# A change to a kernel

A Trainium2 kernel in Tile for eight cores. Each change is traced through the code before it is run; then its result is given, and at the end why.

## The reference

~~~python
import jax, jax.numpy as jnp
from jax import lax
import numpy as np
D_MODEL = 1024
BATCH = 1
SEQ = 256
DEPTH = 1
CHUNK = 64
N_META = 16
POOL_WIDTH = 512
POOL_WINDOWS = (2, 4, 8, 16)
POOL_GROUPS = len(POOL_WINDOWS)
POOL_GROUP_DIM = POOL_WIDTH // POOL_GROUPS
POOL_OUT_DIM = D_MODEL // POOL_GROUPS
CONV_WIDTH = 512
CONV_KERNEL = 31
N_BRANCHES = 2
IN_COLS = POOL_WIDTH + 2 * CONV_WIDTH + N_BRANCHES * D_MODEL
N_EXPERTS = 32
TOP_K = 4
D_EXPERT = D_MODEL
SWIGLU_LIMIT = 7.0
SWIGLU_ALPHA = 1.702
MOE_BLOCK = 256
RMS_EPS = 1e-5
LN_EPS = 1e-5
kernel_name = "hybrid_pool_conformerconv_moe_block"
def rmsnorm(x, g):
    xf = x.astype(jnp.float32)
    y = xf * lax.rsqrt(jnp.mean(xf * xf, axis=-1, keepdims=True) + RMS_EPS)
    return (y * g.astype(jnp.float32)).astype(x.dtype)
def pool_mixer(u, w_grp, scale):
    b, l, _ = u.shape
    uf = u.astype(jnp.float32)
    cs = jnp.cumsum(uf, axis=1)
    t = jnp.arange(1, l + 1, dtype=jnp.float32)[None, :, None]
    outs = []
    for g, w in enumerate(POOL_WINDOWS):
        c = cs[..., g * POOL_GROUP_DIM:(g + 1) * POOL_GROUP_DIM]
        c_prev = jnp.pad(c, ((0, 0), (w, 0), (0, 0)))[:, :l]
        mean = (c - c_prev) / jnp.minimum(t, float(w))
        outs.append(mean - uf[..., g * POOL_GROUP_DIM:(g + 1) * POOL_GROUP_DIM])
    d = jnp.stack(outs, axis=2).astype(u.dtype)
    y = jnp.einsum('blgc,gcd->blgd', d, w_grp).reshape(b, l, D_MODEL)
    return y * scale
def conformer_conv(v, gt, k_dw, b_dw, ln_g, ln_b, w_pw2, b_pw2):
    a = v * jax.nn.sigmoid(gt)
    c = lax.conv_general_dilated(
        a, k_dw[:, None, :], window_strides=(1,),
        padding=[(CONV_KERNEL - 1, 0)],
        dimension_numbers=('NWC', 'WIO', 'NWC'),
        feature_group_count=CONV_WIDTH) + b_dw
    cf = c.astype(jnp.float32)
    mu = jnp.mean(cf, axis=-1, keepdims=True)
    var = jnp.mean(jnp.square(cf - mu), axis=-1, keepdims=True)
    cn = ((cf - mu) * lax.rsqrt(var + LN_EPS) * ln_g.astype(jnp.float32)
          + ln_b.astype(jnp.float32)).astype(v.dtype)
    return jax.nn.silu(cn) @ w_pw2 + b_pw2
def moe_ffn(h, router_w, router_b, w_gu, b_gu, w_dn, b_dn):
    n_tok = h.shape[0]
    logits = h.astype(jnp.float32) @ router_w.astype(jnp.float32) + router_b.astype(jnp.float32)
    top_v, top_i = lax.top_k(logits, TOP_K)
    gates = jax.nn.softmax(top_v, axis=-1)
    n_assign = n_tok * TOP_K
    e_flat = top_i.reshape(-1)
    tok_flat = jnp.arange(n_assign, dtype=jnp.int32) // TOP_K
    g_flat = gates.reshape(-1)
    order = jnp.argsort(e_flat)
    se, stok, sg = e_flat[order], tok_flat[order], g_flat[order]
    counts = jnp.bincount(e_flat, length=N_EXPERTS)
    padded = (counts + MOE_BLOCK - 1) // MOE_BLOCK * MOE_BLOCK
    start = jnp.cumsum(counts) - counts
    pend = jnp.cumsum(padded)
    pstart = pend - padded
    dest = pstart[se] + jnp.arange(n_assign, dtype=jnp.int32) - start[se]
    n_blocks = -(-n_assign // MOE_BLOCK) + N_EXPERTS
    n_slots = n_blocks * MOE_BLOCK
    slot_tok = jnp.zeros((n_slots,), jnp.int32).at[dest].set(stok)
    slot_g = jnp.zeros((n_slots,), jnp.float32).at[dest].set(sg)
    block_e = jnp.minimum(
        jnp.searchsorted(pend, jnp.arange(n_blocks, dtype=pend.dtype) * MOE_BLOCK, side='right'),
        N_EXPERTS - 1)
    def expert_block(args):
        idx, gw, e = args
        xb = h[idx]
        gu = xb @ w_gu[e] + b_gu[e]
        gate, up = gu[:, :D_EXPERT], gu[:, D_EXPERT:]
        gate = jnp.minimum(gate, SWIGLU_LIMIT)
        up = jnp.clip(up, -SWIGLU_LIMIT, SWIGLU_LIMIT)
        act = (up + 1.0) * (gate * jax.nn.sigmoid(gate * SWIGLU_ALPHA))
        y = act @ w_dn[e] + b_dn[e]
        return y * gw[:, None].astype(y.dtype)
    y = lax.map(expert_block, (slot_tok.reshape(n_blocks, MOE_BLOCK),
                               slot_g.reshape(n_blocks, MOE_BLOCK), block_e))
    return jax.ops.segment_sum(y.reshape(n_slots, D_MODEL), slot_tok, num_segments=n_tok)
def setup_float32(seed: int = 0) -> dict:
    key = jax.random.key(0)
    ks = jax.random.split(key, 24)
    f32 = jnp.float32
    n = lambda k, s, sc: jax.random.normal(k, s, f32) * sc
    L_ = DEPTH
    return {
        "x": n(ks[0], (BATCH, SEQ, D_MODEL), 1.0),
        "meta_tokens": n(ks[1], (N_META, D_MODEL), 1.0),
        "norm_mix_g": 1.0 + n(ks[2], (L_, D_MODEL), 0.05),
        "w_in": n(ks[3], (L_, D_MODEL, IN_COLS), D_MODEL ** -0.5),
        "b_in": n(ks[4], (L_, IN_COLS), 0.02),
        "w_pool_grp": n(ks[5], (L_, POOL_GROUPS, POOL_GROUP_DIM, POOL_OUT_DIM), POOL_GROUP_DIM ** -0.5),
        "pool_scale": 1.0 + n(ks[6], (L_, D_MODEL), 0.1),
        "w_dwconv": n(ks[7], (L_, CONV_KERNEL, CONV_WIDTH), CONV_KERNEL ** -0.5),
        "b_dwconv": n(ks[8], (L_, CONV_WIDTH), 0.02),
        "conv_ln_g": 1.0 + n(ks[9], (L_, CONV_WIDTH), 0.05),
        "conv_ln_b": n(ks[10], (L_, CONV_WIDTH), 0.02),
        "w_pw2": n(ks[11], (L_, CONV_WIDTH, D_MODEL), CONV_WIDTH ** -0.5),
        "b_pw2": n(ks[12], (L_, D_MODEL), 0.02),
        "w_out": n(ks[13], (L_, D_MODEL, D_MODEL), D_MODEL ** -0.5),
        "norm_ffn_g": 1.0 + n(ks[14], (L_, D_MODEL), 0.05),
        "router_w": n(ks[15], (L_, D_MODEL, N_EXPERTS), D_MODEL ** -0.5),
        "router_b": n(ks[16], (L_, N_EXPERTS), 0.01),
        "w_gate_up": n(ks[17], (L_, N_EXPERTS, D_MODEL, 2 * D_EXPERT), D_MODEL ** -0.5),
        "b_gate_up": n(ks[18], (L_, N_EXPERTS, 2 * D_EXPERT), 0.02),
        "w_down": n(ks[19], (L_, N_EXPERTS, D_EXPERT, D_MODEL), D_EXPERT ** -0.5),
        "b_down": n(ks[20], (L_, N_EXPERTS, D_MODEL), 0.02),
        "norm_final_g": 1.0 + n(ks[21], (D_MODEL,), 0.05),
    }
def reference_float32(x, meta_tokens, norm_mix_g, w_in, b_in, w_pool_grp, pool_scale,
              w_dwconv, b_dwconv, conv_ln_g, conv_ln_b, w_pw2, b_pw2, w_out,
              norm_ffn_g, router_w, router_b, w_gate_up, b_gate_up, w_down, b_down,
              norm_final_g):
    bsz, seq, d = x.shape
    meta = jnp.broadcast_to(meta_tokens[None].astype(x.dtype), (bsz, N_META, d))
    h = jnp.concatenate([meta, x], axis=1)
    length = seq + N_META
    c0 = POOL_WIDTH
    c1 = c0 + CONV_WIDTH
    c2 = c1 + CONV_WIDTH
    c3 = c2 + D_MODEL
    for l in range(DEPTH):
        xn = rmsnorm(h, norm_mix_g[l])
        proj = xn @ w_in[l] + b_in[l]
        u = proj[..., :c0]
        v = proj[..., c0:c1]
        gt = proj[..., c1:c2]
        g_a = proj[..., c2:c3]
        g_b = proj[..., c3:]
        y_a = pool_mixer(u, w_pool_grp[l], pool_scale[l])
        y_b = conformer_conv(v, gt, w_dwconv[l], b_dwconv[l], conv_ln_g[l], conv_ln_b[l],
                             w_pw2[l], b_pw2[l])
        mixed = jax.nn.sigmoid(g_a) * y_a + jax.nn.sigmoid(g_b) * y_b
        h = h + mixed @ w_out[l]
        hn = rmsnorm(h, norm_ffn_g[l]).reshape(bsz * length, d)
        h = h + moe_ffn(hn, router_w[l], router_b[l], w_gate_up[l], b_gate_up[l],
                        w_down[l], b_down[l]).reshape(bsz, length, d)
    h = rmsnorm(h, norm_final_g)
    return h[:, N_META:]
_drawn_inputs = setup_float32
def setup_float32(seed=0):
    import zlib
    import numpy as np
    out = dict(_drawn_inputs(seed))
    spreads = {}
    factors = {'b_gate_up': 5.768, 'b_down': 6.568}
    for name, (base, spread) in spreads.items():
        noise = np.random.default_rng([zlib.crc32(name.encode()), seed]).standard_normal(out[name].shape)
        drawn = base * np.exp(spread * noise) if base else spread * noise
        out[name] = __import__('jax').numpy.asarray(drawn.astype(out[name].dtype))
    for name, factor in factors.items():
        out[name] = (out[name] * factor).astype(out[name].dtype)
    return out
def setup_inputs():
    return {k: jnp.asarray(v).astype(jnp.bfloat16) for k, v in setup_float32(0).items()}
def reference(**inputs):
    out = reference_float32(**{k: v.astype(jnp.float32) for k, v in inputs.items()})
    return jax.tree.map(lambda v: v.astype(jnp.bfloat16), out)
~~~

## The kernel

This version passes the check below. Parts that the changes do not touch are left out, as marked.

~~~python
import concourse.bass as bass
from concourse import mybir
BF = mybir.dt.bfloat16
F32 = mybir.dt.float32
HF = mybir.dt.float16
ALU = mybir.AluOpType
ACT = mybir.ActivationFunctionType
AX = mybir.AxisListType
C8 = ("core_a", "core_b", "hbm")
RG = [list(range(8))]
D = 1024
NM = 16
L = 272
NE = 4
CAP = 64
EPS = 1e-5
def input_shard_spec():
    return {
        "w_pool_grp": (None, ("core_a", "core_b"), None, "hbm"),
        "pool_scale": (None, C8),
        "w_dwconv": (None, None, C8),
        "b_dwconv": (None, C8),
        "w_pw2": (None, None, C8),
        "b_pw2": (None, C8),
        "w_out": (None, C8, None),
        "w_gate_up": (None, C8, None, None),
        "b_gate_up": (None, C8, None),
        "w_down": (None, C8, None, None),
        "b_down": (None, C8, None),
    }
def kernel(tc, ins, outs):
# ... lines 32 to 34 left out
    def sync_dep(later, earlier, why):
        tc.add_manual_dep(
            later.ins, earlier.ins.name,
            mybir.DependencyInfo(mybir.DependencyClass.Sync, mybir.DependencyReason.DATA),
            reason=why)
    def after(later, earlier):
        tc.add_manual_dep(
            later.ins, earlier.ins.name,
            mybir.DependencyInfo(mybir.DependencyClass.NoSync, mybir.DependencyReason.DATA),
            reason="issue order")
    import contextlib
    with contextlib.ExitStack() as st:
        cst = st.enter_context(tc.tile_pool(name="cst", bufs=1))
        wp = st.enter_context(tc.tile_pool(name="wp", bufs=2))
        wpc = st.enter_context(tc.tile_pool(name="wpc", bufs=1))
        est = contextlib.ExitStack()
        sb = est.enter_context(tc.tile_pool(name="sb", bufs=1))
        c_all = cst.tile([128, 8, 128], HF, name="c_all")
        recv1 = cst.tile([128, 2048], HF, name="recv1")
        hn_all = cst.tile([128, 8, 256], HF, name="hn_all")
        g_all = cst.tile([128, 2, 32], F32, name="g_all")
        recv2 = cst.tile([128, 2048], HF, name="recv2")
        o_all = cst.tile([128, 8, 256], BF, name="o_all")
        ones = cst.tile([128, 128], BF, name="ones")
        nc.vector.memset(ones[:], 1.0)
        ident = cst.tile([128, 128], BF, name="ident")
        nc.gpsimd.affine_select(ident[:], ones[:], pattern=[[-1, 128]], base=0, channel_multiplier=1,
                                compare_op=ALU.is_equal, fill=0.0)
        identh = cst.tile([128, 128], HF, name="identh")
        nc.vector.tensor_copy(identh[:], ident[:])
        tri = cst.tile([128, 128], BF, name="tri")
        nc.gpsimd.affine_select(tri[:], ones[:], pattern=[[1, 128]], base=0, channel_multiplier=-1,
                                compare_op=ALU.is_gt, fill=0.0)
        iota1 = cst.tile([128, CAP], F32, name="iota1")
        nc.gpsimd.iota(iota1[:], pattern=[[1, CAP]], base=1, channel_multiplier=0,
                       allow_small_or_imprecise_dtypes=True)
        nhalf = cst.tile([128, 4], F32, name="nhalf")
        nc.vector.memset(nhalf[:], -0.5)
        eps1 = cst.tile([128, 1], F32, name="eps1")
        nc.vector.memset(eps1[:], EPS)
        warm = cst.tile([128, 4], F32, name="warm")
        nc.scalar.activation(warm[:], nhalf[:], ACT.Sigmoid)
        xt = [sb.tile([128, D], BF, name=f"x{i}") for i in range(2)]
        xm = sb.tile([NM, D], BF, name="xm")
        w_in = sb.tile([128, 8, 512], BF, name="w_in")
        wi = ins["w_in"][0].rearrange("(k p) n -> p k n", p=128)
        rows = sb.tile([64, 128], BF, name="rows")
        b5 = sb.tile([1, 512], BF, name="b5")
        grp = pid // 2
        nc.sync.dma_start(out=xt[0][:], in_=ins["x"][0, 0:128, :])
        nc.sync.dma_start(out=xt[1][:], in_=ins["x"][0, 128:256, :])
        nc.sync.dma_start(out=xm[:], in_=ins["meta_tokens"][:, :])
        nc.sync.dma_start(out=w_in[:, :, 128:192], in_=wi[:, :, bass.ds(512 + pid * 64, 64)])
        nc.sync.dma_start(out=w_in[:, :, 192:256], in_=wi[:, :, bass.ds(1024 + pid * 64, 64)])
        nc.sync.dma_start(out=w_in[:, :, 0:128], in_=wi[:, :, bass.ds(grp * 128, 128)])
        nc.sync.dma_start(out=w_in[:, :, 256:384], in_=wi[:, :, bass.ds(1536 + pid * 128, 128)])
        nc.sync.dma_start(out=w_in[:, :, 384:512], in_=wi[:, :, bass.ds(2560 + pid * 128, 128)])
        nc.vector.memset(rows[:], 0.0)
        nc.scalar.dma_start(out=rows[0:8, :], in_=ins["norm_mix_g"][0].rearrange("(r c) -> r c", c=128))
# ... lines 94 to 104 left out
        bdw = sb.tile([1, 64], BF, name="bdw")
        nc.gpsimd.dma_start(out=bdw[:], in_=ins["b_dwconv"][:, :])
        w_pool = sb.tile([128, 128], BF, name="w_pool")
# ... lines 108 to 112 left out
        def load_gu(e, pool):
            g_l = []
            for k in range(8):
                t_ = pool.tile([128, 2048], BF, name=f"gu{k}", tag=f"gu{k}")
                g_l.append(t_)
                i_ = nc.sync.dma_start(out=t_[:], in_=wgu[0, e, k * 128:(k + 1) * 128, :])
                if len(prev) >= 3:
                    sync_dep(i_, prev[-3], "pace")
                prev.append(i_)
            gu_t.append(g_l)
        def load_dn(e, pool):
            d_l = []
            for k in range(4):
                t_ = pool.tile([128, 2048], BF, name=f"dn{k}", tag=f"dn{k}")
# ... lines 127 to 132 left out
                d_l.append(t_)
                for a in (slice(0, 4), slice(4, 8)) if (e, k) == (NE - 1, 3) else (slice(None),):
                    i_ = nc.sync.dma_start(out=t_[:, a], in_=src[:, a])
                    sync_dep(i_, prev[-3], "pace")
                    prev.append(i_)
# ... lines 138 to 142 left out
        sel = cst.tile([128, 2, 32], HF, name="sel")
        nc.vector.memset(sel[:], 0.0)
        for t in range(2):
            with nc.allow_low_precision("0/1 sums"):
                nc.vector.tensor_reduce(out=sel[:, t, t * 16:(t + 1) * 16],
                                        in_=ident[:].rearrange("p (r j) -> p j r", r=8), axis=AX.X, op=ALU.add)
        identf = cst.tile([128, 128], F32, name="identf")
        nc.vector.tensor_copy(identf[:], ident[:])
        m4 = cst.tile([128, 128], F32, name="m4")
        id32 = cst.tile([128, 32], F32, name="id32")
        nc.vector.tensor_reduce(out=id32[:], in_=ident[:].rearrange("p (q j) -> p j q", q=4), axis=AX.X, op=ALU.add)
        for q in range(4):
            nc.vector.tensor_copy(m4[:, q * 32:(q + 1) * 32], id32[:])
        ident2 = cst.tile([128, 64], BF, name="ident2")
        nc.vector.tensor_tensor(ident2[:], ident[:, 0:64], ident[:, 64:128], op=ALU.add)
        ptab = cst.tile([128, 8, 4], F32, name="ptab")
        nc.vector.memset(ptab[:], 0.0)
        for g, w in enumerate((2, 4, 8, 16)):
            nc.vector.memset(ptab[:, 2 * g:2 * g + 2, g:g + 1], 1.0 / w)
        pcoef = cst.tile([128, 4], F32, name="pcoef")
        nc.vector.tensor_copy(pcoef[:], ptab[:, bass.ds(pid, 1), :].rearrange("p a g -> p (a g)"))
        with tc.collective(replica_groups=RG, shared_outs=[c_all[:], recv1[:], hn_all[:], g_all[:], recv2[:], o_all[:]],
                           sems=7) as cc:
            s_c, s_r1, s_hn, s_g, s_f, s_f3, s_o = cc.sems
            with tc.psum_pool(name="psA", bufs=8) as pp:
                def bank(dt=F32):
                    n = 512 if dt == F32 else 1024
                    return pp.tile([128, n], dt, name="bank", tag="bank")
                pr_ps = bank(BF)
                nc.tensor.transpose(pr_ps[:, 0:64], rows[:], ident[0:64, 0:64])
                cols = cst.tile([128, 64], F32, name="cols")
# ... lines 174 to 176 left out
                onel = sb.tile([1, L], BF, name="onel")
                nc.vector.memset(onel[:], 1.0)
                ss = sb.tile([128, 3], F32, name="ss")
                nc.vector.memset(ss[:], 1.0)
                junk = sb.tile([128, D], BF, name="junk", tag="tA0")
                junk2 = sb.tile([128, D], BF, name="junk2", tag="tA1")
                nc.scalar.activation(junk[:], xt[0][:], ACT.Square, accum_out=ss[:, 0:1])
                nc.vector.scalar_tensor_tensor(out=junk2[:], in0=xt[1][:], scalar=1.0, in1=xt[1][:], op0=ALU.mult,
                                               op1=ALU.mult, accum_out=ss[:, 1:2])
                junk3 = sb.tile([NM, D], BF, name="junk3", tag="tC")
                nc.scalar.activation(junk3[:], xm[:], ACT.Square, accum_out=ss[0:NM, 2:3])
                rs = sb.tile([128, 3], F32, name="rs")
                nc.vector.tensor_scalar(rs[:], ss[:], 1.0 / D, EPS, op0=ALU.mult, op1=ALU.add)
                pow_i = nc.gpsimd.tensor_tensor(rs[:], rs[:], nhalf[:, 0:3], op=ALU.pow)
                wdiag = sb.tile([128, 16, 64], BF, name="wdiag")
                wd_i = nc.gpsimd.tensor_tensor(
                    wdiag[:], ident2[:].unsqueeze(1).to_broadcast([128, 16, 64]),
                    cols[:, 32:48].unsqueeze(2).to_broadcast([128, 16, 64]), op=ALU.mult)
                after(wd_i, pow_i)
                def pool_dma(**kw):
                    after(nc.gpsimd.dma_start(**kw), wd_i)
                w_pw2 = sb.tile([128, 4, 128], BF, name="w_pw2")
                pool_dma(out=w_pw2[:], in_=ins["w_pw2"][0].rearrange("(p k) n -> p k n", k=4))
                lnp = sb.tile([128, 8], BF, name="lnp")
                pool_dma(out=lnp[:, 0:4], in_=ins["conv_ln_g"][0].rearrange("(p k) -> p k", k=4))
                pool_dma(out=lnp[:, 4:8], in_=ins["conv_ln_b"][0].rearrange("(p k) -> p k", k=4))
                lnf = sb.tile([128, 8], F32, name="lnf")
                nc.gpsimd.tensor_copy(lnf[:], lnp[:])
                w_out = sb.tile([128, D], BF, name="w_out")
                pool_dma(out=w_out[:], in_=ins["w_out"][0])
                xown = sb.tile([32, D], BF, name="xown")
                xv = ins["x"][0].rearrange("(t q) d -> t q d", t=2)
                pool_dma(out=xown[:], in_=xv[:, bass.ds(pid * 16, 16), :])
                rw = sb.tile([128, 8, 32], BF, name="rw")
                pool_dma(out=rw[:], in_=ins["router_w"][0].rearrange("(p k) n -> p k n", k=8))
                gfr = sb.tile([128, 8], BF, name="gfr")
                pool_dma(out=gfr[:], in_=ins["norm_ffn_g"][0].rearrange("(p k) -> p k", k=8))
                rb = sb.tile([1, 32], BF, name="rb")
                pool_dma(out=rb[:], in_=ins["router_b"][:, :])
                bgu = cst.tile([9, NE, 2, 128], BF, name="bgu")
# ... lines 217 to 219 left out
                bdn = cst.tile([NE, D], BF, name="bdn")
                pool_dma(out=bdn[:], in_=ins["b_down"][0])
                gfin = sb.tile([4, 256], BF, name="gfin")
                pool_dma(out=gfin[:], in_=ins["norm_final_g"].rearrange("(q f) -> q f", q=4))
                e8 = cst.tile([9, 8, 64], BF, name="e8")
# ... lines 225 to 227 left out
                q4 = cst.tile([4, 4, 32], BF, name="q4")
# ... lines 229 to 232 left out
                xs = [sb.tile([128, D], HF, name=f"xs{i}", tag=f"tA{i}") for i in range(2)]
                xsm = sb.tile([NM, D], HF, name="xsm", tag="tC")
# ... lines 235 to 237 left out
                xT = sb.tile([128, 8, L], HF, name="xT", tag="tD")
                for k in range(8):
# ... lines 240 to 246 left out
                    else:
                        nc.vector.tensor_scalar(xT[:, k, :], tp[:, 0:L], g_mix(k), None, op0=ALU.mult)
                def proj(c0, t0):
                    ps = bank()
                    nc.tensor.matmul(ps[:, 0:L - t0], b5[:, c0:c0 + 128], onel[:, t0:L], start=True, stop=False)
                    for k in range(8):
                        nc.tensor.matmul(ps[:, 0:L - t0], w_in[:, k, c0:c0 + 128], xT[:, k, t0:L],
                                         start=False, stop=k == 7)
                    return ps
                ps_vg = proj(128, 0)
                a2 = sb.tile([128, 288], HF, name="a2")
                nc.vector.memset(a2[:], 0.0)
                sg = sb.tile([128, L], F32, name="sg", tag="sg")
# ... lines 260 to 270 left out
                c_sb = sb.tile([128, 128], HF, name="c_sb")
                nc.vector.tensor_copy(c_sb[:], c_ps[:, 0:128])
                inc = cc.remote_dma_broadcast_einops(c_all[:], c_sb[:], remote_sem=s_c, repeat="R p f -> S p R f")
                cc.wait_inc(s_c, inc, acquire=[c_all[:]])
                rw32 = sb.tile([128, 8, 32], F32, name="rw32")
                nc.gpsimd.tensor_copy(rw32[:], rw[:])
                ps_ga = proj(256, NM)
                ps_gb = proj(384, NM)
                sga = sb.tile([128, 256], F32, name="sga")
                sgb = sb.tile([128, 256], F32, name="sgb")
                nc.scalar.activation(sga[:], ps_ga[:, 0:256], ACT.Sigmoid)
                nc.scalar.activation(sgb[:], ps_gb[:, 0:256], ACT.Sigmoid)
                u = sb.tile([128, L], F32, name="u", tag="u")
                nc.vector.tensor_copy(u[:], ps_u[:, 0:L])
                win = [u]
                for i, w in enumerate((1, 2, 4, 8)):
                    s_ = sb.tile([128, L], F32, name=f"win{i}", tag="win", bufs=3)
# ... lines 288 to 291 left out
                for g in range(4):
                    n_ = sb.tile([128, 256], HF if g == 3 else F32, name=f"dacc{g}", tag="dacc", bufs=2)
# ... lines 294 to 299 left out
                m1 = sb.tile([128, 256], F32, name="m1")
                nc.vector.scalar_tensor_tensor(out=m1[:], in0=ya_ps[:, 0:256], scalar=cols[:, 16:17], in1=sga[:],
                                               op0=ALU.mult, op1=ALU.mult)
                st6 = sb.tile([128, 2, 6], F32, name="st6")
                mv = sb.tile([128, 2, 2], F32, name="mv")
                cn = sb.tile([128, 2, 512], HF, name="cn", tag="tA0")
                lrs = sb.tile([128, 2], F32, name="lrs")
                cview = c_all[:].rearrange("p r (t c) -> p t r c", t=2)
                ccop = sb.tile([128, 2, 512], HF, name="ccop", tag="tA1")
# ... lines 309 to 317 left out
                sl = sb.tile([128, 4, 256], HF, name="sl", tag="tC")
# ... lines 319 to 325 left out
                m2 = sb.tile([128, 256], F32, name="m2", tag="sg")
                nc.vector.scalar_tensor_tensor(out=m2[:], in0=yb_ps[:, 0:256], scalar=cols[:, 17:18], in1=sgb[:],
                                               op0=ALU.add, op1=ALU.mult)
                mixed = sb.tile([128, 256], HF, name="mixed")
                nc.vector.tensor_tensor(mixed[:], m1[:], m2[:], op=ALU.add)
                part1 = sb.tile([128, 2048], HF, name="part1", tag="tD")
# ... lines 332 to 341 left out
                inc = cc.remote_dma_broadcast_einops(recv1[:], part1[:], remote_sem=s_r1,
                                                     rearrange="R (S j) f -> S (R j) f")
                cc.wait_inc(s_r1, inc, acquire=[recv1[:]])
                gf_ps = bank()
                nc.tensor.matmul(gf_ps[:, 0:256], q4[:].rearrange("a b c -> a (b c)"), gfin[:], start=True, stop=True)
                gfb = cst.tile([128, 256], F32, name="gfb")
# ... lines 348 to 350 left out
                rbb = sb.tile([32, 32], F32, name="rbb")
# ... lines 352 to 371 left out
                hq = cst.tile([128, 256], F32, name="hq")
                nc.vector.tensor_copy(hq[:], hq_ps[:, 0:256])
                ssq = sb.tile([128, 1], F32, name="ssq")
                hjunk = sb.tile([128, 256], BF, name="hjunk")
                nc.scalar.activation(hjunk[:], hq_ps[:, 0:256], ACT.Square, accum_out=ssq[:])
                hgT = sb.tile([128, 8, 32], F32, name="hgT", tag="u")
# ... lines 378 to 381 left out
                hrs = sb.tile([128, 1], F32, name="hrs")
                nc.vector.tensor_scalar(hrs[:], sm_ps[:, 0:1], 1.0 / D, EPS, op0=ALU.mult, op1=ALU.add)
                nc.gpsimd.tensor_tensor(hrs[:], hrs[:], nhalf[:, 0:1], op=ALU.pow)
                hnq = sb.tile([128, 256], HF, name="hnq")
                nc.vector.tensor_scalar(hnq[:], hq[:], hrs[:], None, op0=ALU.mult)
                inc = cc.remote_dma_broadcast_einops(hn_all[:], hnq[:], remote_sem=s_hn,
                                                     repeat="R (i j) f -> S (R j) i f", sizes={"j": 16})
                cc.wait_inc(s_hn, inc, acquire=[hn_all[:]])
                lg_ps = bank()
                for k in range(8):
                    nc.tensor.matmul(lg_ps[0:32, 0:32], hgT[:, k, :], rw32[:, k, :], start=k == 0, stop=k == 7)
                lg = sb.tile([32, 32], F32, name="lg")
                nc.vector.scalar_tensor_tensor(out=lg[:], in0=lg_ps[0:32, 0:32], scalar=hrs[0:32, :], in1=rbb[:],
                                               op0=ALU.mult, op1=ALU.add)
                m8 = sb.tile([32, 8], F32, name="m8")
                nc.vector.max(out=m8[:], in_=lg[:])
                nm = sb.tile([32, 1], F32, name="nm")
                nc.vector.tensor_scalar(nm[:], m8[:, 0:1], -1.0, None, op0=ALU.mult)
                ex = sb.tile([32, 32], F32, name="ex")
                nc.scalar.activation(ex[:], lg[:], ACT.Exp, bias=nm[:])
                exm = sb.tile([32, 32], F32, name="exm")
                es = sb.tile([32, 1], F32, name="es")
# ... lines 404 to 406 left out
                gt = sb.tile([32, 32], F32, name="gt")
                nc.vector.tensor_scalar(gt[:], exm[:], es[:], None, op0=ALU.mult)
                inc = cc.remote_dma_broadcast_einops(g_all[:], gt[:], remote_sem=s_g,
                                                     repeat="R (t j) e -> S (R j) t e", sizes={"j": 16})
                cc.wait_inc(s_g, inc, acquire=[g_all[:]])
            est.close()
            wp3 = st.enter_context(tc.tile_pool(name="wp3", bufs=1, reuse_waits="tile"))
            lt = st.enter_context(tc.tile_pool(name="lt", bufs=1, reuse_waits="tile"))
# ... lines 415 to 417 left out
            with tc.psum_pool(name="acc", bufs=1) as pacc, tc.psum_pool(name="pf", bufs=1) as pf, \
                    tc.psum_pool(name="psB", bufs=3) as pp:
                def bank(dt=F32):
                    n = 512 if dt == F32 else 1024
                    return pp.tile([128, n], dt, name="bankB", tag="bankB")
                g4 = lt.tile([128, 2, 4], F32, name="g4")
                nc.vector.tensor_copy(g4[:], g_all[:, :, bass.ds(pid * 4, 4)])
                g4b = lt.tile([128, 2, 4], BF, name="g4b")
                nc.vector.tensor_copy(g4b[:], g4[:])
                mk = lt.tile([128, 2, 4], BF, name="mk")
# ... lines 428 to 432 left out
                pos = lt.tile([128, 8], F32, name="pos")
                nc.vector.scalar_tensor_tensor(out=pos[:], in0=rk_ps[:, 0:8], scalar=1.0,
                                               in1=mk[:].rearrange("p t e -> p (t e)"), op0=ALU.add, op1=ALU.mult)
                S = lt.tile([128, 8, CAP], HF, name="S")
                nc.vector.tensor_tensor(S[:], iota1[:].unsqueeze(1).to_broadcast([128, 8, CAP]),
                                        pos[:].unsqueeze(2).to_broadcast([128, 8, CAP]), op=ALU.is_equal)
                xg = lt.tile([128, 8, NE * CAP], HF, name="xg")
# ... lines 440 to 450 left out
                sgT = lt.tile([128, NE, 2, 128], HF, name="sgT")
                for t in range(2):
                    Sg = lt.tile([128, NE, 2, CAP], HF, name=f"Sg{t}")
# ... lines 454 to 463 left out
                cntf = lt.tile([1, 8], F32, name="cntf")
                nc.vector.tensor_copy(cntf[:, 0:4], rk_ps[0:1, 8:12])
                nc.vector.tensor_reduce(out=cntf[:, 4:5], in_=rk_ps[0:1, 8:12], axis=AX.X, op=ALU.max)
                cnt_i = lt.tile([1, 8], mybir.dt.int32, name="cnt_i")
                nc.vector.tensor_copy(cnt_i[:, 0:5], cntf[:, 0:5])
                cnt = nc.values_load(cnt_i[0:1, 4:5], min_val=0, max_val=256)
                g4T = lt.tile([4, 2, 128], BF, name="g4T")
# ... lines 471 to 474 left out
                acc = [[pacc.tile([128, 512], F32, name=f"acc{t}{h}") for h in range(2)] for t in range(2)]
# ... lines 476 to 479 left out
                def act(pg, pu, sfx, last=False):
                    n = 1 if sfx else 2
                    ga = lt.tile([128, 512], HF, name="ga" + sfx, bufs=n)
                    nc.vector.tensor_scalar(ga[:], pg[:], 7.0, None, op0=ALU.min)
                    sg_ = lt.tile([128, 512], HF, name="sgm" + sfx, bufs=n)
                    sig_i = nc.scalar.activation(sg_[:], ga[:], ACT.Sigmoid, scale=1.702)
                    if last:
                        after(nc.scalar.activation(warm[:], ones[:, 0:4], ACT.Sqrt), sig_i)
                    up = lt.tile([128, 512], HF, name="up" + sfx, bufs=n)
                    nc.vector.tensor_scalar(up[:], pu[:], 8.0, -6.0, op0=ALU.min, op1=ALU.max)
                    nc.vector.tensor_tensor(ga[:], up[:], ga[:], op=ALU.mult)
                    av = lt.tile([128, 8, CAP], HF, name="av" + sfx, bufs=n)
                    nc.vector.tensor_tensor(av[:].rearrange("p m s -> p (m s)"), ga[:], sg_[:], op=ALU.mult)
                    return av
                def gate_up(e):
                    pg, pu = bank(), bank()
                    for gi, ps in ((0, pg), (1, pu)):
                        nc.tensor.matmul(ps[:], bgu[:, e, gi, :], e8[:].rearrange("a b c -> a (b c)"), start=True,
                                         stop=False, skip_group_check=True)
                    for k in range(8):
                        if k == 4:
                            yield
                        for gi, ps in ((0, pg), (1, pu)):
                            for m in range(8):
                                c0 = gi * 1024 + m * 128
                                nc.tensor.matmul(ps[:, m * CAP:(m + 1) * CAP], gu_t[e][k][:, c0:c0 + 128],
                                                 xg[:, k, e * CAP:(e + 1) * CAP],
                                                 start=False, stop=k == 7, skip_group_check=True)
                    yield act(pg, pu, "", e == NE - 1)
                def down(av, dw, sfx=""):
                    py = bank()
                    for k in range(8):
                        for h in range(2):
                            nc.tensor.matmul(py[h * 64:(h + 1) * 64, :], av[:, k, :],
                                             dw[k // 2][:, k % 2, :].rearrange("p (q h f) -> p q h f", h=2,
                                                                                               f=128)[:, :, h, :],
                                             start=k == 0, stop=k == 7, tile_position=(0, h * 64), skip_group_check=True)
                    ysb = lt.tile([128, 512], HF, name="ysb" + sfx, bufs=1 if sfx else 2)
                    nc.scalar.copy(ysb[:], py[:])
                    return ysb
                def combine(sc, ysb):
                    for t in range(2):
                        for h in range(2):
                            nc.tensor.matmul(acc[t][h][:], sc(t)[h * 64:(h + 1) * 64, :],
                                             ysb[h * 64:(h + 1) * 64, :], start=False, stop=False,
                                             tile_position=(h * 64, 0), skip_group_check=True)
                def down_q(c, av):
                    py = bank()
                    for k in range(8):
                        for h in range(2):
                            nc.tensor.matmul(py[h * 64:(h + 1) * 64, 0:128], av[:, k, :],
                                             dn_t[NE - 1][c][:, k, h * 128:(h + 1) * 128], start=k == 0, stop=k == 7,
                                             tile_position=(0, h * 64), skip_group_check=True)
                    yq = lt.tile([128, 128], HF, name="yq", bufs=2)
                    if c % 2:
                        nc.vector.tensor_copy(yq[:], py[:, 0:128])
                    else:
                        nc.scalar.copy(yq[:], py[:, 0:128])
                    return yq
                def combine_q(c, yq):
                    for t in range(2):
                        for h in range(2):
                            nc.tensor.matmul(acc[t][h][:, c * 128:(c + 1) * 128], sgT[h * 64:(h + 1) * 64, NE - 1, t, :],
                                             yq[h * 64:(h + 1) * 64, :], start=False, stop=True,
                                             tile_position=(h * 64, 0), skip_group_check=True)
                fgu = [wp.tile([128, 2048], BF, name=f"gu{k}", tag=f"gu{k}") for k in range(2)]
                fdn = [wp.tile([128, 2048], BF, name=f"dn{k}", tag=f"dn{k}") for k in range(4)]
                def overflow():
                    with tc.If(cnt > CAP, preferred_fallthrough_block=False), tc.For_i(0, NE, 1) as e:
                        pe = lt.tile([128, 2], F32, name="pe")
                        nc.vector.tensor_copy(pe[:].unsqueeze(2), pos[:].rearrange("p (t e) -> p t e", t=2)[:, :, bass.ds(e, 1)])
                        ge = lt.tile([128, 2], F32, name="ge")
                        nc.vector.tensor_copy(ge[:].unsqueeze(2), g4[:, :, bass.ds(e, 1)])
                        be = lt.tile([9, 2, 128], BF, name="be")
                        nc.vector.tensor_copy(be[:], bgu[:, bass.ds(e, 1)].rearrange("m a g p -> m (a g) p"))
                        ce = nc.values_load(cnt_i[0:1, bass.ds(e, 1)], min_val=0, max_val=256)
                        with tc.For_i(CAP, ce, CAP):
                            nc.vector.tensor_scalar(pe[:], pe[:], -float(CAP), None, op0=ALU.add)
                            So = lt.tile([128, 2, CAP], HF, name="So")
                            nc.vector.tensor_tensor(So[:], iota1[:].unsqueeze(1).to_broadcast([128, 2, CAP]),
                                                    pe[:].unsqueeze(2).to_broadcast([128, 2, CAP]), op=ALU.is_equal)
                            Sgo = lt.tile([128, 2, 2, CAP], HF, name="Sgo")
                            for a in range(2):
                                nc.vector.tensor_tensor(Sgo[:, :, a, :], So[:], ge[:].unsqueeze(2).to_broadcast(
                                    [128, 2, CAP]), op=ALU.mult)
                            ps = bank()
                            for k in range(8):
                                for t in range(2):
# ... lines 568 to 570 left out
                            xo = lt.tile([128, 8, CAP], HF, name="xo")
                            nc.vector.tensor_tensor(xo[:], ps[:].rearrange("p (k s) -> p k s", k=8),
                                                    cols[:, 8:16].unsqueeze(2).to_broadcast([128, 8, CAP]), op=ALU.mult)
                            ps = bank(HF)
                            for t in range(2):
                                nc.tensor.transpose(ps[:, t * 128:(t + 1) * 128], Sgo[:, t].rearrange("p a s -> p (a s)"),
                                                    identh[:])
                            sgo = lt.tile([128, 2, 128], HF, name="sgo")
                            nc.vector.tensor_copy(sgo[:].rearrange("p t n -> p (t n)"), ps[:, 0:256])
                            pg, pu = bank(), bank()
                            for gi, ps in ((0, pg), (1, pu)):
                                nc.tensor.matmul(ps[:], be[:, gi, :], e8[:].rearrange("a b c -> a (b c)"), start=True,
                                                 stop=False, skip_group_check=True)
                            with tc.For_i(0, 8, 2) as k:
                                xk = lt.tile([128, 2, CAP], HF, name="xk")
# ... lines 586 to 589 left out
                                for a in range(2):
                                    for gi, ps in ((0, pg), (1, pu)):
                                        for m in range(8):
                                            c0 = gi * 1024 + m * 128
                                            nc.tensor.matmul(ps[:, m * CAP:(m + 1) * CAP], fgu[a][:, c0:c0 + 128],
                                                             xk[:, a, :], start=False, stop=True, skip_group_check=True)
                            for k in range(4):
                                nc.gpsimd.dma_start(
# ... lines 598 to 600 left out
                            yo = down(av, [t_[:].rearrange("p (a n) -> p a n", a=2) for t_ in fdn], "o")
                            combine(lambda t: sgo[:, t, :], yo)
                f_ps = pf.tile([128, 512], F32, name="f_ps")
                ssf = lt.tile([128, 1], F32, name="ssf")
                fjunk = lt.tile([128, 256], BF, name="fjunk")
                def sum_q(qs):
                    for q in qs:
                        for t in range(2):
                            nc.tensor.matmul(f_ps[q * 32:(q + 1) * 32, 0:256], sel[:, t, :],
                                             recv2[:, q * 512 + t * 256:q * 512 + (t + 1) * 256],
                                             start=False, stop=t == 1, tile_position=(0, q * 32), skip_group_check=True)
                    ps_ = slice(qs[0] * 32, (qs[-1] + 1) * 32)
                    nc.scalar.activation(fjunk[ps_, :], f_ps[ps_, 0:256], ACT.Square, accum_out=ssf[ps_, :])
                with tc.manual_schedule(engines={mybir.EngineType.PE}):
                    nc.tensor.matmul(f_ps[:, 0:256], identf[:], hq[:], start=True, stop=False, skip_group_check=True)
                    g = [gate_up(e) for e in range(NE)]
                    run = lambda e: [v for v in g[e]][-1]
                    av0 = run(0)
                    av1 = run(1)
                    y0 = down(av0, dn_t[0])
                    av2 = run(2)
                    combine(lambda t: sgT[:, 0, t, :], y0)
                    y1 = down(av1, dn_t[1])
                    combine(lambda t: sgT[:, 1, t, :], y1)
                    overflow()
                    next(g[3])
                    y2 = down(av2, dn_t[2])
                    av3 = next(g[3])
                    combine(lambda t: sgT[:, 2, t, :], y2)
                    yq = [None] * 4
                    for c in range(3):
                        yq[c] = down_q(c, av3)
                        if c:
                            combine_q(c - 1, yq[c - 1])
                    combine_q(2, yq[2])
                    part2 = lt.tile([128, 4, 2, 256], HF, name="part2")
                    for t in range(2):
                        for h, cp in ((0, nc.vector.tensor_copy), (1, nc.scalar.copy)):
                            cp(part2[:, 0:3, t, h * 128:(h + 1) * 128], acc[t][h][:, 0:384].rearrange("p (q f) -> p q f", q=3))
                    inc = cc.remote_dma_broadcast_einops(
                        recv2[:, 0:1536], part2[:, 0:3].rearrange("p q t f -> p (q t f)"), remote_sem=s_f,
                        rearrange="R (S j) f -> S (R j) f")
                    yq[3] = down_q(3, av3)
                    combine_q(3, yq[3])
                    for t in range(2):
                        for h, cp in ((0, nc.vector.tensor_copy), (1, nc.scalar.copy)):
                            cp(part2[:, 3, t, h * 128:(h + 1) * 128], acc[t][h][:, 384:512])
                    inc3 = cc.remote_dma_broadcast_einops(
                        recv2[:, 1536:2048], part2[:, 3].rearrange("p t f -> p (t f)"), remote_sem=s_f3,
                        rearrange="R (S j) f -> S (R j) f")
                    cc.wait_inc(s_f, inc, acquire=[recv2[:, 0:1536]])
                    sum_q([0, 1, 2])
                    cc.wait_inc(s_f3, inc3, acquire=[recv2[:, 1536:2048]])
                    sum_q([3])
                    sm2 = bank()
                    nc.tensor.matmul(sm2[:, 0:1], m4[:], ssf[:], start=True, stop=True)
                std = lt.tile([128, 1], F32, name="std")
                nc.scalar.activation(std[:], sm2[:, 0:1], ACT.Sqrt, scale=1.0 / D, bias=eps1[:])
                nc.vector.reciprocal(std[:], std[:])
                oq = lt.tile([128, 256], BF, name="oq")
                nc.vector.scalar_tensor_tensor(out=oq[:], in0=f_ps[:, 0:256], scalar=std[:], in1=gfb[:], op0=ALU.mult,
                                               op1=ALU.mult)
                inc = cc.remote_dma_broadcast_einops(o_all[:], oq[:], remote_sem=s_o,
                                                     repeat="R (i j) f -> S (R j) i f", sizes={"j": 16})
                cc.wait_inc(s_o, inc, acquire=[o_all[:]])
        ov = out[0].rearrange("(t p) (q f) -> p t q f", t=2, q=4)
        oa = o_all[:].rearrange("p (q t) f -> p t q f", t=2)
        nc.sync.dma_start(out=ov[:, 0], in_=oa[:, 0])
        nc.scalar.dma_start(out=ov[:, 1], in_=oa[:, 1])
~~~

## The check

Each version is built for the chip and then run in the instruction-level simulator with its race detector on. The run must end, and the outputs must be finite and agree with the reference within bounds. A version can fail by a data race, a semaphore race, a deadlock, NaN or inf, wrong values, a read of memory that it has not written, or a refusal by the build. The simulator fills memory that was never written with NaN and refuses most reads of bytes that still belong to an earlier tile. Tile gives a tile its slot at its first write; tiles of one tag take their slots in the order in which the code first writes them, while other ready work may be reordered; a deadlock over slots is found when the kernel is built. The race detector takes semaphore waits and drains, with what follows from them, as order. Queue order serves between TensorE's matmuls and transposes, except in the row-tile case below; on another engine it does not order a compute instruction's write after an earlier compute instruction's read, whatever the distance. It also counts as data races, when nothing orders them, two engines on one PSUM bank and 32-partition quadrant, reads included; two matmuls from different row tiles of one tiling mode into one bank and quadrant; and two Pool instructions in which different Q7 cores both read or both write the same 16 partitions, the cores being counted from each operand's start partition. A wait on an engine's compute instruction covers its earlier compute instructions. Most reads of SBUF or PSUM bytes last written under another tensor's name are refused, padding included.

## Change 1, to the kernel above

~~~diff
--- before.py
+++ after.py
@@ -54,7 +54,7 @@
         hn_all = cst.tile([128, 8, 256], HF, name="hn_all")
         g_all = cst.tile([128, 2, 32], F32, name="g_all")
         recv2 = cst.tile([128, 2048], HF, name="recv2")
-        o_all = cst.tile([128, 8, 256], BF, name="o_all")
+        o_all = cst.tile([128, 8, 258], BF, name="o_all")
         ones = cst.tile([128, 128], BF, name="ones")
         nc.vector.memset(ones[:], 1.0)
         ident = cst.tile([128, 128], BF, name="ident")
@@ -162,8 +162,8 @@
         pcoef = cst.tile([128, 4], F32, name="pcoef")
         nc.vector.tensor_copy(pcoef[:], ptab[:, bass.ds(pid, 1), :].rearrange("p a g -> p (a g)"))
         with tc.collective(replica_groups=RG, shared_outs=[c_all[:], recv1[:], hn_all[:], g_all[:], recv2[:], o_all[:]],
-                           sems=7) as cc:
-            s_c, s_r1, s_hn, s_g, s_f, s_f3, s_o = cc.sems
+                           sems=9) as cc:
+            s_c, s_r1, s_hn, s_g, s_f0, s_f2, s_f3, s_o, s_o3 = cc.sems
             with tc.psum_pool(name="psA", bufs=8) as pp:
                 def bank(dt=F32):
                     n = 512 if dt == F32 else 1024
@@ -531,7 +531,7 @@
                                              dn_t[NE - 1][c][:, k, h * 128:(h + 1) * 128], start=k == 0, stop=k == 7,
                                              tile_position=(0, h * 64), skip_group_check=True)
                     yq = lt.tile([128, 128], HF, name="yq", bufs=2)
-                    if c % 2:
+                    if c == 1:
                         nc.vector.tensor_copy(yq[:], py[:, 0:128])
                     else:
                         nc.scalar.copy(yq[:], py[:, 0:128])
@@ -601,18 +601,34 @@
                             yo = down(av, [t_[:].rearrange("p (a n) -> p a n", a=2) for t_ in fdn], "o")
                             combine(lambda t: sgo[:, t, :], yo)
                 f_ps = pf.tile([128, 512], F32, name="f_ps")
-                ssf = lt.tile([128, 1], F32, name="ssf")
                 fjunk = lt.tile([128, 256], BF, name="fjunk")
-                def sum_q(qs):
+                oq = lt.tile([128, 258], BF, name="oq")
+                def send_f(qs, sem):
+                    r = slice(qs[0] * 512, (qs[-1] + 1) * 512)
+                    return cc.remote_dma_broadcast_einops(
+                        recv2[:, r], part2[:, qs[0]:qs[-1] + 1].rearrange("p q t f -> p (q t f)"), remote_sem=sem,
+                        rearrange="R (S j) f -> S (R j) f")
+                def sum_q(qs, ps):
                     for q in qs:
                         for t in range(2):
-                            nc.tensor.matmul(f_ps[q * 32:(q + 1) * 32, 0:256], sel[:, t, :],
+                            nc.tensor.matmul(ps[q * 32:(q + 1) * 32, 0:256], sel[:, t, :],
                                              recv2[:, q * 512 + t * 256:q * 512 + (t + 1) * 256],
                                              start=False, stop=t == 1, tile_position=(0, q * 32), skip_group_check=True)
-                    ps_ = slice(qs[0] * 32, (qs[-1] + 1) * 32)
-                    nc.scalar.activation(fjunk[ps_, :], f_ps[ps_, 0:256], ACT.Square, accum_out=ssf[ps_, :])
+                def send_o(qs, ps, sem):
+                    r = slice(qs[0] * 32, (qs[-1] + 1) * 32)
+                    nc.scalar.activation(fjunk[r, :], ps[r, 0:256], ACT.Square, accum_out=oq[r, 256:258].bitcast(F32))
+                    nc.vector.tensor_tensor(oq[r, 0:256], ps[r, 0:256], gfb[r, :], op=ALU.mult)
+                    return cc.remote_dma_broadcast_einops(
+                        o_all[:, qs[0] * 2:qs[-1] * 2 + 2, :], oq[r, :], remote_sem=sem,
+                        repeat="R (i j) f -> S (R j) i f", sizes={"j": 16})
+                def evac(c0, c1):
+                    for t in range(2):
+                        for h, cp in ((0, nc.vector.tensor_copy), (1, nc.scalar.copy)):
+                            cp(part2[:, c0:c1, t, h * 128:(h + 1) * 128],
+                               acc[t][h][:, c0 * 128:c1 * 128].rearrange("p (q f) -> p q f", f=128))
                 with tc.manual_schedule(engines={mybir.EngineType.PE}):
-                    nc.tensor.matmul(f_ps[:, 0:256], identf[:], hq[:], start=True, stop=False, skip_group_check=True)
+                    nc.tensor.matmul(f_ps[0:96, 0:256], identf[:, 0:96], hq[:], start=True, stop=False,
+                                     skip_group_check=True)
                     g = [gate_up(e) for e in range(NE)]
                     run = lambda e: [v for v in g[e]][-1]
                     av0 = run(0)
@@ -627,43 +643,42 @@
                     y2 = down(av2, dn_t[2])
                     av3 = next(g[3])
                     combine(lambda t: sgT[:, 2, t, :], y2)
-                    yq = [None] * 4
-                    for c in range(3):
-                        yq[c] = down_q(c, av3)
-                        if c:
-                            combine_q(c - 1, yq[c - 1])
-                    combine_q(2, yq[2])
                     part2 = lt.tile([128, 4, 2, 256], HF, name="part2")
-                    for t in range(2):
-                        for h, cp in ((0, nc.vector.tensor_copy), (1, nc.scalar.copy)):
-                            cp(part2[:, 0:3, t, h * 128:(h + 1) * 128], acc[t][h][:, 0:384].rearrange("p (q f) -> p q f", q=3))
-                    inc = cc.remote_dma_broadcast_einops(
-                        recv2[:, 0:1536], part2[:, 0:3].rearrange("p q t f -> p (q t f)"), remote_sem=s_f,
-                        rearrange="R (S j) f -> S (R j) f")
-                    yq[3] = down_q(3, av3)
-                    combine_q(3, yq[3])
-                    for t in range(2):
-                        for h, cp in ((0, nc.vector.tensor_copy), (1, nc.scalar.copy)):
-                            cp(part2[:, 3, t, h * 128:(h + 1) * 128], acc[t][h][:, 384:512])
-                    inc3 = cc.remote_dma_broadcast_einops(
-                        recv2[:, 1536:2048], part2[:, 3].rearrange("p t f -> p (t f)"), remote_sem=s_f3,
-                        rearrange="R (S j) f -> S (R j) f")
-                    cc.wait_inc(s_f, inc, acquire=[recv2[:, 0:1536]])
-                    sum_q([0, 1, 2])
+                    y0 = down_q(0, av3)
+                    y1 = down_q(1, av3)
+                    combine_q(0, y0)
+                    combine_q(1, y1)
+                    evac(0, 2)
+                    inc0 = send_f([0, 1], s_f0)
+                    y2 = down_q(2, av3)
+                    combine_q(2, y2)
+                    evac(2, 3)
+                    inc2 = send_f([2], s_f2)
+                    y3 = down_q(3, av3)
+                    combine_q(3, y3)
+                    evac(3, 4)
+                    inc3 = send_f([3], s_f3)
+                    f3_ps = bank()
+                    nc.tensor.matmul(f3_ps[96:128, 0:256], identf[96:128, 96:128], hq[96:128, :], start=True, stop=False,
+                                     tile_position=(96, 96), skip_group_check=True)
+                    cc.wait_inc(s_f0, inc0, acquire=[recv2[:, 0:1024]])
+                    sum_q([0, 1], f_ps)
+                    cc.wait_inc(s_f2, inc2, acquire=[recv2[:, 1024:1536]])
+                    sum_q([2], f_ps)
+                    inco = send_o([0, 1, 2], f_ps, s_o)
                     cc.wait_inc(s_f3, inc3, acquire=[recv2[:, 1536:2048]])
-                    sum_q([3])
-                    sm2 = bank()
-                    nc.tensor.matmul(sm2[:, 0:1], m4[:], ssf[:], start=True, stop=True)
-                std = lt.tile([128, 1], F32, name="std")
-                nc.scalar.activation(std[:], sm2[:, 0:1], ACT.Sqrt, scale=1.0 / D, bias=eps1[:])
-                nc.vector.reciprocal(std[:], std[:])
-                oq = lt.tile([128, 256], BF, name="oq")
-                nc.vector.scalar_tensor_tensor(out=oq[:], in0=f_ps[:, 0:256], scalar=std[:], in1=gfb[:], op0=ALU.mult,
-                                               op1=ALU.mult)
-                inc = cc.remote_dma_broadcast_einops(o_all[:], oq[:], remote_sem=s_o,
-                                                     repeat="R (i j) f -> S (R j) i f", sizes={"j": 16})
-                cc.wait_inc(s_o, inc, acquire=[o_all[:]])
-        ov = out[0].rearrange("(t p) (q f) -> p t q f", t=2, q=4)
-        oa = o_all[:].rearrange("p (q t) f -> p t q f", t=2)
-        nc.sync.dma_start(out=ov[:, 0], in_=oa[:, 0])
-        nc.scalar.dma_start(out=ov[:, 1], in_=oa[:, 1])
+                    sum_q([3], f3_ps)
+                    inco3 = send_o([3], f3_ps, s_o3)
+                cc.wait_inc(s_o, inco, acquire=[o_all[:, 0:6, :]])
+                cc.wait_inc(s_o3, inco3, acquire=[o_all[:, 6:8, :]])
+                ssa = lt.tile([128, 2], F32, name="ssa")
+                nc.vector.tensor_reduce(out=ssa[:], in_=o_all[:, :, 256:258].bitcast(F32).rearrange(
+                    "p (q t) o -> p t (q o)", t=2), axis=AX.X, op=ALU.add)
+                nc.scalar.activation(ssa[:], ssa[:], ACT.Sqrt, scale=1.0 / D, bias=eps1[:])
+                nc.vector.reciprocal(ssa[:], ssa[:])
+                oo = lt.tile([128, 2, 4, 256], BF, name="oo", tag="xg")
+                ov = out[0].rearrange("(t p) d -> p t d", t=2)
+                for t, eng in ((0, nc.sync), (1, nc.scalar)):
+                    nc.vector.tensor_scalar(oo[:, t], o_all[:].rearrange("p (q t) f -> p t q f", t=2)[:, t, :, 0:256],
+                                            ssa[:, t:t + 1], None, op0=ALU.mult)
+                    eng.dma_start(out=ov[:, t, :], in_=oo[:, t].rearrange("p q f -> p (q f)"))
~~~

### Trace

1. The diff in order.
 - `o_all` grows from [128,8,256] to [128,8,258] BF.
 - `sems` goes from 7 to 9: s_f becomes s_f0 and s_f2, and s_o3 is new.
 - `down_q` copies c=3 on ScalarE instead of VectorE.
 - `ssf` goes; `oq` becomes [128,258] BF and is made earlier; `send_f`, `send_o` and `evac` are new; `sum_q` takes its PSUM tile.
 - The first `f_ps` matmul covers partitions 0-95. A new bankB tile `f3_ps` holds partitions 96-127.
 - Columns are sent as [0,1], [2], [3]; outputs as [0,1,2] and [3].
 - `sm2`, `std` and the last scaling go. `ssa`, and `oo` on tag "xg", replace them after the gather.

2. PSUM slots: does `f3_ps = bank()` find one? The printed pools are 4 acc + 1 f_ps + 3 bankB = 8 banks. From expert 3 the tag's tiles are first written in this order: pg, pu, y2's py, q0, q1, q2, q3, f3. If f3 takes q1's slot, it needs q1's `nc.vector.tensor_copy(yq[:], py[:, 0:128])`, which needs only down_q(1), earlier on PE. q0 and q1 need act of expert 3, whose inputs are also earlier. There is no cycle.

3. `yq` has two buffers: y0 slot 0, y1 slot 1, y2 slot 0, y3 slot 1. y2's copy needs combine_q(0) finished, and y3's needs combine_q(1); both stand ahead of down_q(2) on PE. The rebinding of `y2` comes after `combine(lambda t: sgT[:, 2, t, :], y2)` has run.

4. `evac(0, 2)` reads acc columns 0:256 on VectorE and ScalarE, while combine_q(2) writes columns 256:384 of the same banks. Can they collide? They touch the same tiles, and Tile serialises two engines within one PSUM tensor by bank. Each acc[t][h] has one copying engine. Shapes: [128,2,128] on both sides, then [128,1,128] for 2:3 and 3:4. Every part2 column is written before its send.

5. Sends of `recv2`: [0,1] gives r=0:1024 against part2 2·512; [2] gives 1024:1536; [3] gives 1536:2048. `sum_q` reads q*512+t*256, inside the acquired ranges: 0:1024 after s_f0, 1024:1536 after s_f2, the rest after s_f3. Each semaphore has one broadcast and one wait, so no other increment can meet a wait. Is there a cycle among cores? The f sends need only local work; send_o([0,1,2]) needs s_f0 and s_f2; send_o([3]) needs s_f3. The waits for s_o and s_o3 follow both output sends. None loops.

6. Accumulation bits. The `f_ps[0:96, 0:256]` start clears and then sets quadrants 0-2; `sum_q` with q=0..2 adds there. In f3, `identf[96:128, 96:128]` with `hq[96:128, :]` yields hq rows 96-127, clears only quadrant 3 of its bank and sets its 256 columns. The Trainium skill's PSUM page states exactly this scope, bank × written quadrants. sum_q([3]) then adds on f3_ps[96:128].

7. Row tiles: the f3 identity matmul is K=32 at (96,96), while sum_q([3]) is K=128 at (0,96). Do they race in one bank and quadrant? Both are TensorE. The check counts different row tiles of one tiling mode; here one has 32 rows and the other 128, so the modes differ, and the 128-row tile contains rows 96-127. Queue order then serves, and matmuls complete in program order. Position 96 suits 32-row operands starting at partition 96 and output starting at 96.

8. `send_o`: ScalarE and VectorE both read `ps[r, 0:256]`, one bank and the same quadrants. The two share a tensor, so Tile orders them. ScalarE writes oq bytes 512:516, VectorE bytes 0:512, disjoint. The send reads all 516 bytes after both. The fp32 accumulator starts at byte 512 of a 516-byte row, a multiple of 4. `accum_out` went to an unset `ssf` before, so it overwrites. `gfb` and `hq` are in `cst` and live. `fjunk` is written on disjoint partitions.

9. Gather indices: [0,1,2] gives 96 partitions, i=6, target `o_all[:, 0:6, :]`; [3] gives 32 partitions, i=2, target 6:8. Partition q*32+t*16+j lands at o_all[R*16+j, 2q+t], so the token is t*128+R*16+j. Together the two writes cover all eight blocks, including columns 256:258.

10. The final sum: `o_all[:, :, 256:258].bitcast(F32)` is [128,8,1] with block step 129 fp32. "p (q t) o -> p t (q o)" gives [128,2,4] with steps 129 and 258, since o has size 1; it is expressible as one stride if the builder folds a size-1 dim. The reduce sums four quarter-row squares per token, which is what `m4` did. Sqrt with scale 1/1024 and eps, reciprocal, then f·gfin times that: the old formula with one extra bf16 rounding. The output is fp32, so no low-precision refusal arises.

11. Does carrying an fp32 in two BF columns bring a NaN? The low half may, as bf16, look like NaN when bits 14-7 are all ones, about one in 256. Arithmetic never reads it as bf16: `tensor_scalar` takes 0:256, and the reduce reads fp32. Only the remote copy sees it under BF, same dtype on both sides, so bytes move unchanged. Whether the simulator inspects a copied value is not settled by printed lines; it stays a residual risk.

12. `oo` on tag "xg": 2·4·256·2 = 4096 bytes, the same as xg's 8·256·2. xg's readers are the expert matmuls, all earlier, so its release comes. Each `oo[:, t]` is fully written before its DMA, and `ov[:, t, :]` is [128,1024] matching p (q f) with column q*256+f. `ssa` is written whole by the reduce before use. Space grows by some tens of bytes.

13. Weighing. No access was left unordered, no index off, no unwritten byte read. The riskiest new access is the packed fp32 sum through `oq[r, 256:258]` and `o_all`; it closes on alignment, on both gathers covering 0:8, and on `cc.wait_inc(s_o3, inco3, acquire=[o_all[:, 6:8, :]])`. What remains is a NaN check on the copy, or a refusal of the (q o) view, neither shown by the code. The forecast is that this version passes.

Verdict before the run: it passes the check (chance of passing: 69 in 100).

### Result

The version produced NaN or inf.

~~~text
concourse.bass_interp.WorkerFailure: Worker process crashed during simulation: 3 (exit code 1), 5 (exit code 1)
Worker 3 raised bass_rust.NonfiniteError: oq_766 has 1 nan elements, 0.0040374677002583985%
(The other workers' errors are in this exception's `raised`, and on stderr.)
~~~

## Trying a fix

Step 11's residual risk occurred: `oq_766`, one NaN in 0.0040375%, is one of 96·258 = 24768 BF elements, so the `[0, 1, 2]` send on worker 3. The repair sends the sum as two true BF numbers, rounded value and remainder, so that every element of the payload is finite under its declared type.

~~~diff
--- before.py
+++ after.py
@@ -603,4 +603,5 @@
                 f_ps = pf.tile([128, 512], F32, name="f_ps")
                 fjunk = lt.tile([128, 256], BF, name="fjunk")
+                ssf = lt.tile([128, 1], F32, name="ssf")
                 oq = lt.tile([128, 258], BF, name="oq")
                 def send_f(qs, sem):
@@ -617,5 +618,8 @@
                 def send_o(qs, ps, sem):
                     r = slice(qs[0] * 32, (qs[-1] + 1) * 32)
-                    nc.scalar.activation(fjunk[r, :], ps[r, 0:256], ACT.Square, accum_out=oq[r, 256:258].bitcast(F32))
+                    nc.scalar.activation(fjunk[r, :], ps[r, 0:256], ACT.Square, accum_out=ssf[r, :])
+                    nc.vector.tensor_copy(oq[r, 256:257], ssf[r, :])
+                    nc.vector.scalar_tensor_tensor(out=oq[r, 257:258], in0=oq[r, 256:257], scalar=-1.0, in1=ssf[r, :],
+                                                   op0=ALU.mult, op1=ALU.add)
                     nc.vector.tensor_tensor(oq[r, 0:256], ps[r, 0:256], gfb[r, :], op=ALU.mult)
                     return cc.remote_dma_broadcast_einops(
@@ -673,6 +677,7 @@
                 cc.wait_inc(s_o3, inco3, acquire=[o_all[:, 6:8, :]])
                 ssa = lt.tile([128, 2], F32, name="ssa")
-                nc.vector.tensor_reduce(out=ssa[:], in_=o_all[:, :, 256:258].bitcast(F32).rearrange(
-                    "p (q t) o -> p t (q o)", t=2), axis=AX.X, op=ALU.add)
+                ssq8 = lt.tile([128, 8], F32, name="ssq8")
+                nc.vector.tensor_tensor(ssq8[:].unsqueeze(2), o_all[:, :, 256:257], o_all[:, :, 257:258], op=ALU.add)
+                nc.vector.tensor_reduce(out=ssa[:], in_=ssq8[:].rearrange("p (q t) -> p t q", t=2), axis=AX.X, op=ALU.add)
                 nc.scalar.activation(ssa[:], ssa[:], ACT.Sqrt, scale=1.0 / D, bias=eps1[:])
                 nc.vector.reciprocal(ssa[:], ssa[:])
~~~

Columns 256 and 257 now hold finite BF numbers whose sum keeps about 16 bits of the fp32 sum, and both are written before each send. `ssf` is written on disjoint partitions, and Tile orders its readers. The two small tiles add little space. The main remaining risk is a fault in the second send or the gather that the early stop hid, such as one at the `f3_ps` row tile. Chance of passing: 80 in 100.

The patched version passed the check.

The run confirms that two BF numbers per sum pass the finite test, and that the outputs computed from them agree within the bounds; the patched version was not run on a chip. The patch removes what the message reports at its source: columns 256 and 257 hold real BF values. Both sends and the late scaling stay. It gives up the exact fp32 sum and adds three VectorE instruction sites. The three hunks were tested only together.

## Why change 1 failed

The deciding rule comes from the message: a value is tested for NaN under the dtype through which it is accessed, and the broadcast's read of `oq[r, :]` takes all 258 columns as BF. The fp32 sums themselves can be finite. Before the change, the sum of squares stayed in `ssf`, an F32 tile, and `oq` held 256 true BF results.

On a chip only the checker objects: the Trainium skill's DMA page describes the default operation as a memcpy and a cast as source and destination dtypes differing, which they do not here.

The trace in hindsight. Step 11 reached the place and left it as "a residual risk". Its "about one in 256" was never multiplied out: `send_o` packs 96 + 32 sums on each core, 1024 over eight cores, so about four hits are expected if the low bits are evenly spread. If copies are inspected, failure is close to certain, so the forecast turned on that one question. It was assumed in the kernel's favour without support.

The printed lines showed the hazard: `oq = lt.tile([128, 258], BF, name="oq")`, the bitcast output, and `oq[r, :]` sent whole under BF. The check also fails a version for NaN or inf, and nothing printed exempts a copy.

Step 13 closed the packed sum on alignment, coverage and a wait, none of which bears on how its bits read as bf16. Its other worry, a refusal of the `(q o)` view, did not come true: the failing version was built with that view and reached the simulator. The patched version no longer uses it. Step 9's coverage of the eight blocks holds.

To carry over. When a change packs an fp32 value into a bf16 tile by bitcast and then moves the tile under bf16, count how many low halves can have an all-ones exponent, because this simulator tests the moved elements under the access's dtype.
